# A change to a kernel

A Trainium2 kernel in raw Bass. Each change is traced through the code before it is run; then its result is given, and at the end why.

## The inputs

From the reference program:

~~~python
D_MODEL = 1024
BATCH = 1
SEQ = 512
DEPTH = 1
HEAD_DIM = 64
MOBA_HEADS = 8
MOBA_WIDTH = MOBA_HEADS * HEAD_DIM
MOBA_BLOCK = 256
MOBA_TOPK = 3
MOBA_Q_BLOCK = 64
ALIBI_MAX = 8.0
GLA_HEADS = 4
GLA_DK = 64
GLA_DV = 128
GLA_KEY_WIDTH = GLA_HEADS * GLA_DK
GLA_VAL_WIDTH = GLA_HEADS * GLA_DV
GLA_GATE_RANK = 16
GLA_GATE_TAU = 16.0
GLA_CHUNK = 64
MIX_WIDTH = MOBA_WIDTH + GLA_VAL_WIDTH
PROJ_WIDTH = 3 * MOBA_WIDTH + 2 * GLA_KEY_WIDTH + 2 * GLA_VAL_WIDTH + GLA_GATE_RANK
N_EXPERTS = 32
TOP_K = 4
D_EXPERT = D_MODEL
SWIGLU_ALPHA = 1.702
SWIGLU_LIMIT = 7.0
MOE_ROW_BLOCK = 128
PLE_DIM = 256
EPS = 1e-6
kernel_name = 'hybrid_moba_gla_moe_ple'
_drawn_inputs = setup_inputs
def setup_inputs(seed: int = 0) -> dict:
    key = jax.random.key(seed)
    ks = jax.random.split(key, 19)
    L = DEPTH
    def nrm(k, shape, scale):
        return jax.random.normal(k, shape, jnp.float32) * scale
    return {
        'x': nrm(ks[0], (BATCH, SEQ, D_MODEL), 1.0),
        'p': nrm(ks[1], (DEPTH, BATCH, SEQ, PLE_DIM), 1.0),
        'g_mix': 1.0 + nrm(ks[2], (L, D_MODEL), 0.01),
        'w_in': nrm(ks[3], (L, D_MODEL, PROJ_WIDTH), D_MODEL ** -0.5),
        'w_gla_gate': nrm(ks[4], (L, GLA_GATE_RANK, GLA_KEY_WIDTH), GLA_GATE_RANK ** -0.5),
        'b_gla_gate': nrm(ks[5], (L, GLA_KEY_WIDTH), 0.1),
        'g_gla_norm': 1.0 + nrm(ks[6], (L, GLA_DV), 0.01),
        'w_out': nrm(ks[7], (L, MIX_WIDTH, D_MODEL), MIX_WIDTH ** -0.5),
        'g_ffn': 1.0 + nrm(ks[8], (L, D_MODEL), 0.01),
        'w_router': nrm(ks[9], (L, D_MODEL, N_EXPERTS), D_MODEL ** -0.5),
        'b_router': nrm(ks[10], (L, N_EXPERTS), 0.01),
        'w1': nrm(ks[11], (L, N_EXPERTS, D_MODEL, 2 * D_EXPERT), D_MODEL ** -0.5),
        'b1': nrm(ks[12], (L, N_EXPERTS, 2 * D_EXPERT), 0.01),
        'w2': nrm(ks[13], (L, N_EXPERTS, D_EXPERT, D_MODEL), D_EXPERT ** -0.5),
        'b2': nrm(ks[14], (L, N_EXPERTS, D_MODEL), 0.01),
        'w_ple_gate': nrm(ks[15], (L, D_MODEL, D_MODEL), D_MODEL ** -0.5),
        'w_ple_proj': nrm(ks[16], (L, PLE_DIM, D_MODEL), PLE_DIM ** -0.5),
        'g_ple': 1.0 + nrm(ks[17], (L, D_MODEL), 0.01),
        'g_final': 1.0 + nrm(ks[18], (D_MODEL,), 0.01),
    }
def setup_inputs(seed=0):
    import zlib
    import numpy as np
    out = dict(_drawn_inputs(seed))
    spreads = {}
    factors = {'g_gla_norm': 12.562,
     'b1': 25.215,
     'b2': 96.544,
     'g_ple': 200.0,
     'g_final': 199.029,
     'g_mix': 2.981,
     'g_ffn': 11.529,
     'b_router': 13.264}
    for name, (base, spread) in spreads.items():
        noise = np.random.default_rng([zlib.crc32(name.encode()), seed]).standard_normal(out[name].shape)
        drawn = base * np.exp(spread * noise) if base else spread * noise
        out[name] = __import__('jax').numpy.asarray(drawn.astype(out[name].dtype))
    for name, factor in factors.items():
        out[name] = (out[name] * factor).astype(out[name].dtype)
    return out
~~~

## The kernel

This version passes the check below. Parts that the changes do not touch are left out, as marked.

~~~python
from contextlib import ExitStack
import concourse.bass as bass
from concourse import mybir
F32 = mybir.dt.float32
I32 = mybir.dt.int32
U32 = mybir.dt.uint32
U8 = mybir.dt.uint8
F32R = mybir.dt.float32r
ALU = mybir.AluOpType
ACT = mybir.ActivationFunctionType
AX = mybir.AxisListType
P = 128
SEQ = 512
D = 1024
NT = SEQ // P
NC = D // P
# ... lines 17 to 22 left out
NE = 32
TOPK = 4
CAP = 96
# ... lines 26 to 33 left out
NK = 12
WRING = 6
HRING = 4
# ... lines 37 to 42 stand in the diff
    with ctx:
        def sb(name, shape, dt=F32):
            return ctx.enter_context(nc.sbuf_tensor(name, shape, dt))
        def sem(name):
            return ctx.enter_context(nc.semaphore(name))
        f_rows = nc.dram_tensor("f_rows", (SEQ + CAP, D), F32, kind="Internal").ap()
        y_sums = nc.dram_tensor("y_sums", (NZ * CAP, D), F32, kind="Internal").ap()
# ... lines 50 to 54 left out
        _, HL = scope(("skip3", [P, 8192], F32), ("HL", [P, HRING, 2, 2048], F32R))
        W = sb("W", [P, 24576])
# ... lines 57 to 71 left out
        kraw = in_w(19456, 2, SEQ)
        G = in_w(20480, 2, SEQ)
        eG = in_w(21504, 2, SEQ)
# ... lines 75 to 81 stand in the diff
        b2s = actT[:].rearrange("p c n -> p (c n)")[CAP:P, 3 * D:4 * D]
        YR = actT[:].rearrange("p c n -> p (c n)")[0:CAP, 3 * D:4 * D]
        ident = sb("ident", [P, P])
        before = sb("before", [P, P])
# ... lines 86 to 88 left out
        tok = sb("tok", [P, NT + 1])
# ... lines 90 to 124 left out
        gcol = sb("gcol", [CAP, 1])
# ... lines 126 to 141 left out
        pleo = wst[:, 1, :, :].rearrange("p a b -> p (a b)").rearrange("p (t n) -> p t n", t=NT)
# ... lines 143 to 153 left out
        ohJ = M[:, 1024:2560].rearrange("p (a j) -> p a j", j=CAP)
        xcmp = M[:, 1024:1024 + NEXTRA * NE].rearrange("p (b e) -> p b e", b=NEXTRA)
        full, has, Jm = (M[:, a:a + NT * NE].rearrange("p (t e) -> p t e", t=NT) for a in (3424, 3552, 3680))
        oh_tok = M[:, 4640:5152].rearrange("p (a e) -> p a e", e=NE)
        BB, _, HIDr, HIDTh, HIDTl, T1, T2, SIG, XG, XTh, XTl, W45, _, sel = scope(
# ... lines 159 to 179 left out
        gple = actf[:, 0:D]
# ... lines 181 to 186 left out
        ps = ctx.enter_context(nc.psum_tensor("ps", [P, 8, 512], F32))
# ... lines 188 to 190 left out
        bias_in = sem("bias_in")
# ... lines 192 to 196 left out
        ple_ld = sem("ple_ld")
# ... lines 198 to 229 left out
        rg_ready = sem("rg_ready")
# ... lines 231 to 257 left out
        ft_out = sem("ft_out")
# ... lines 259 to 264 left out
        oh_ready = sem("oh_ready")
        tok_done = sem("tok_done")
        tab_ready = sem("tab_ready")
# ... lines 268 to 274 left out
        pp_out = sem("pp_out")
        ple_scaled = sem("ple_scaled")
# ... lines 277 to 283 left out
        bb_hi = sem("bb_hi")
# ... lines 285 to 287 left out
        w_hi = sem("w_hi")
        w_lo = sem("w_lo")
        piece_used = sem("piece_used")
# ... lines 291 to 298 left out
        gffn_in = sem("gffn_in")
# ... lines 300 to 304 left out
        slot_gates_out = sem("slot_gates_out")
        gcol_ready = sem("gcol_ready")
# ... lines 307 to 313 left out
        gple_in = sem("gple_in")
# ... lines 315 to 335 left out
        slope = [2.0 ** (-8.0 * (h + 1) / MH) for h in range(MH)]
        dbase = [0, 128, 384, 768]
        def first_block(b):
# ... lines 339 to 349 stand in the diff
            if s < 4:
                return b * 32 + (16 if k < WRING else 32)
            return b * 32 + (0 if k < WRING else 16)
        def load_chunk(sp, b, k, e, slot=None):
# ... lines 354 to 358 left out
                src = w1[0, bass.ds(e, 1), c:c + 256, n:n + 1024]
            slot = k % WRING if slot is None else slot
            sp.dma_start(w_slot(slot).rearrange("p (c n) -> p c n", c=2),
                         src.rearrange("o (c p) n -> p (o c) n", p=P)).then_inc(w_in_s[slot], 16)
        def load_expert(sp, b, e, before_e):
            for k in range(NK):
                sp.wait_ge(w_lo, b * NK + (k - 7))
                load_chunk(sp, b, k, before_e if k in (4, 5) else e)
        def load_gate(sp, b, g):
            sp.dma_start(w_slot(2 + g).rearrange("p (c n) -> p c n", c=2),
                         w_ple_gate[0, 256 * g:256 * (g + 1), :].rearrange("(c p) n -> p c n", p=P)).then_inc(w_in_s[2 + g], 16)
        def tail_parts(t):
            return [(0, D)] if t < NT - 1 else [(0, 512), (512, D)]
# ... lines 372 to 375 left out
        def _(sp):
# ... lines 377 to 379 left out
            sp.dma_start(vraw[8:16, :], g_ffn[0].rearrange("(c p) -> c p", p=P)).then_inc(vec_in, 16)
# ... lines 381 to 388 left out
            sp.dma_start(y_sums.rearrange("(i r) n -> r i n", r=CAP), zero.unsqueeze(1).to_broadcast([CAP, NZ, D])).then_inc(y_zeroed, 16)
            sp.dma_start(f_rows[SEQ:, :], zero).then_inc(y_zeroed, 16)
            wo_v = w_out[0].rearrange("(c p) n -> p c n", p=P)
            for n in range(2):
                if n == 0:
# ... lines 394 to 402 stand in the diff
            sp.wait_ge(s_done, NT * MH)
            for k in range(2, 4):
                load_chunk(sp, 0, k, 0)
            sp.wait_ge(wo_done, 2 * NT - 1)
            sp.dma_start(wpp, w_ple_proj[0].rearrange("(c p) n -> p c n", p=P)).then_inc(ple_ld, 16)
            sp.dma_start(prow, p[0, 0].rearrange("(t p) n -> p t n", p=P)).then_inc(ple_ld, 16)
            sp.wait_ge(lg_done, NT)
            for r in range(4):
                sp.dma_start(b1raw[r * NE:(r + 1) * NE, :], b1[0, :, r * 512:(r + 1) * 512]).then_inc(bias_in, 16)
            sp.dma_start(b2s, b2[0]).then_inc(b2_in, 16)
            for k in range(6, 10):
                sp.wait_ge(w_lo, k - 5)
# ... lines 415 to 419 left out
            sp.dma_start(gple, g_ple[0].partition_broadcast(P)).then_inc(gple_in, 16)
            load_expert(sp, 1, 1, 0)
            sp.wait_ge(tab_ready, 1)
# ... lines 423 to 429 left out
            for k in (4, 5):
                sp.wait_ge(w_lo, (n + NE) * NK + (k - 11))
                load_chunk(sp, n + NE, k, last_e, k - 4)
            for g in range(4):
                sp.wait_ge(w_lo, (n + NE) * NK + (g - 5))
# ... lines 435 to 441 stand in the diff
            sp.dma_start(gfin, g_final.partition_broadcast(P)).then_inc(gfin_in, 16)
            for t in range(NT):
# ... lines 444 to 448 left out
        def _(pool):
# ... lines 450 to 461 left out
            pool.dma_start(b_all[:], b_router[0].partition_broadcast(P)).then_inc(small_in, 16)
# ... lines 463 to 514 left out
            pool.tensor_tensor(asked[:], tok[0:1, 0:1], tok[0:1, 0:1], ALU.add).then_inc(x_asked, 1)
# ... lines 516 to 524 left out
                                        compute_op=ALU.add).then_inc(y_added, 16)
            def add_block(b):
                pool.wait_ge(yr_out, 2 * b + 2)
# ... lines 528 to 542 stand in the diff
                    gather(NE + 1 + i)
                    add_block(NE - 1 + i)
            pool.wait_ge(w_lo, (n + NE) * NK - 1)
            pool.tensor_tensor(held[:], tok[0:1, 0:1], tok[0:1, 0:1], ALU.add).then_inc(blocks_done, 1)
# ... lines 547 to 552 left out
        def _(act):
# ... lines 554 to 557 left out
            for g in range(NC):
                act.wait_ge(proj, g + 1)
                act.activation(aTh[:, g], ps[:, g % 4], ACT.Copy, scale=vc[:, g:g + 1]).then_inc(proj_out, 1)
                if g == 3:
                    act.wait_ge(vec_in, 80)
                    act.activation(wagh[:], wag[:], ACT.Copy).then_inc(wag_hi, 1)
            def upper(i):
                act.wait_ge(wst_in[0], 16 * (i + 1))
                for k in range(4):
# ... lines 567 to 572 left out
                    act.activation(PWh[:, 2 * k:2 * k + 2], wst[:, 0, 2 * k:2 * k + 2], ACT.Copy).then_inc(p_hi, 1)
            def evac(g, dst, scale=1.0):
                act.wait_ge(proj, g + 1)
                act.activation(dst, ps[0:dst.shape[0], g % 4], ACT.Copy, scale=scale).then_inc(proj_out, 1)
# ... lines 577 to 609 left out
            for hp in range(2):
                act.wait_ge(proj, GRP["ktok"] + hp + 1)
                act.activation(ktok[:, :, hp * P:(hp + 1) * P], ps[:, (GRP["ktok"] + hp) % 4].rearrange("p (t f) -> p t f", t=NT),
                               ACT.Copy).then_inc(proj_out, 1)
# ... lines 614 to 617 left out
            for t in range(NT):
                g = GRP["r"] + t
                act.wait_ge(proj, g + 1)
                if t >= 1:
                    act.wait_ge(rg_ready, t)
                else:
                    act.wait_ge(gla_kq, 6)
                act.activation(rg[:, t], ps[:, g % 4], ACT.Copy).then_inc(sig_r, 1)
                act.activation(tmpG[:, 0], ps[:, g % 4], ACT.Sigmoid).then_inc(proj_out, 1)
# ... lines 627 to 631 left out
            def pt_copy(u):
# ... lines 633 to 636 left out
                act.activation(PTs[:, u % 2, 0:n], ps[:, 6 + u % 2, 0:n], ACT.Copy).then_inc(pt_out, 1)
# ... lines 638 to 647 left out
            for t in range(NT):
# ... lines 649 to 666 left out
                act.activation(actT[:, 0:4, t * P:(t + 1) * P], ps[:, 2].rearrange("p (c q) -> p c q", c=4), ACT.Copy).then_inc(tm_out, 1)
                if t >= 1:
                    store_f(t - 1)
            def split_hi(b, k, tail_k=None):
                if tail_k is not None:
                    act.wait_ge(w_in_s[k - 4], b * 32 + 16)
                    act.wait_ge(piece_used, b * NK + (k - 9))
                    act.activation(HL[:, k % HRING, 0], w_slot(k - 4), ACT.Copy).then_inc(w_hi, 1)
                    return
                act.wait_ge(w_in_s[k % WRING], landed(b, k))
                if not first_block(b) or k >= 4:
                    act.wait_ge(piece_used, chunks_before(b, k))
                act.activation(HL[:, k % HRING, 0], w_slot(k), ACT.Copy).then_inc(w_hi, 1)
            for k in range(4):
                split_hi(0, k)
            h_square(NT - 1)
            store_f(NT - 1)
            for c in range(2):
                act.wait_ge(pt2_done, c + 1)
# ... lines 686 to 691 stand in the diff
            def ple_square(t):
                act.wait_ge(pp_done, t + 1)
                act.activation(pleo[:, t], ple_rows(t), ACT.Square, accum_out=ss[:, 7:8]).then_inc(pp_ss, 1)
            def ple_scale(t):
                act.wait_ge(pp_rs, t + 1)
                act.activation(pleo[:, t], ple_rows(t), ACT.Copy, scale=rstd[:, 5:6]).then_inc(pp_out, 1)
            def move_out(b, h):
                act.wait_ge(th_done, b * 2 + (h + 1))
                act.activation(HIDTh[:, 4 * h:4 * h + 4], ps[:, 2 * h, 0:4 * CAP].rearrange("p (f j) -> p f j", f=4),
                               ACT.Copy).then_inc(hth_out, 1)
            def sigmoid(b, h):
                act.wait_ge(glu_min, b * 2 + (h + 1))
                act.activation(SIG[:], T1[:], ACT.Sigmoid, scale=ALPHA).then_inc(sig_done, 1)
            def split_x(b):
                act.wait_ge(xt_done, b + 1)
                if not first_block(b):
                    act.wait_ge(piece_used, chunks(b - 1, 9))
                act.activation(halves(XTh[:]), ps[:, 6:8, 0:4 * CAP], ACT.Copy).then_inc(xh_ready, 1)
            def choose_bias(b):
                if first_block(b):
                    act.wait_ge(pair_ready, 1)
                else:
# ... lines 714 to 722 stand in the diff
                    act.activation(YR[:, i * 512:(i + 1) * 512], ps[0:CAP, 4 + i], ACT.Copy, scale=gcol[:]).then_inc(yr_out, 1)
            def expert_block(b, second=False):
                split_hi(b, 0)
                split_x(b)
                split_hi(b, 1)
                sigmoid(b - 1, 1)
                split_hi(b, 2)
                choose_bias(b)
                split_hi(b, 3)
                split_hi(b, 4)
                move_out(b - 1, 1)
                for k in range(5, 8):
                    split_hi(b, k)
                sigmoid(b, 0)
                split_hi(b, 8)
                split_hi(b, 9)
                store_y(b - 1, chunks(b, 5), second)
# ... lines 740 to 768 stand in the diff
            act.wait_ge(tab_ready, 1)
            n = extra_count(act)
            with act.Fori(0, n + (NE - 2)) as i:
                expert_block(i + 2)
            sigmoid(n + (NE - 1), 1)
            split_hi(n + NE, 4, 0)
            move_out(n + (NE - 1), 1)
            split_hi(n + NE, 5, 0)
            def gate_hi(g):
                act.wait_ge(w_in_s[2 + g], (n + NE) * 32 + (16 if g < 2 else 0))
                act.wait_ge(piece_used, (n + NE) * NK + (g - 3))
                act.activation(HL[:, (2 + g) % HRING, 0], w_slot(2 + g), ACT.Copy).then_inc(w_hi, 1)
            for g in range(3):
                gate_hi(g)
            act.wait_ge(piece_used, (n + NE) * NK)
            act.wait_ge(y_added, (n + (NE - 1)) * 16)
            for i in range(2):
                act.activation(YR[:, i * 512:(i + 1) * 512], ps[0:CAP, 4 + i], ACT.Copy).then_inc(last_out, 1)
# ... lines 787 to 793 left out
            def h2_turned(t):
                for i in range(2):
# ... lines 796 to 798 left out
                    act.activation(h2Th[:, t % 2, 4 * i:4 * i + 4], ps[:, 6 + i].rearrange("p (c q) -> p c q", c=4), ACT.Copy).then_inc(h2h_out, 1)
            h2_turned(0)
            for t in range(NT):
# ... lines 802 to 804 left out
                for i, (lo, hi) in enumerate(tail_parts(t)):
# ... lines 806 to 808 left out
                    act.activation(SG[:, t % 2, lo:hi], ps[:, a:a + 2].rearrange("p a n -> p (a n)")[:, lo:hi], ACT.Sigmoid).then_inc(gm_sig, 1)
# ... lines 810 to 813 left out
        def _(pe):
# ... lines 815 to 831 left out
            pe.wait_ge(at_lo, NC)
# ... lines 833 to 888 left out
            def turn_h(t, i):
                pe.wait_ge(h_ready, 2 * t + i + 1)
                if i == 0:
                    pe.wait_ge(om_out, min(t + 2, NT))
                else:
                    pe.wait_ge(on_ready, min(t + 2, NT))
                for c in range(4):
                    last = pe.transpose(ps[:, i, c * P:(c + 1) * P], H[:, t, (4 * i + c) * P:(4 * i + c + 1) * P], ident[:])
                last.then_inc(ft_done, 1)
# ... lines 898 to 900 left out
            def router(t):
                pe.wait_ge(ft_out, 2 * t + 2)
                pe.wait_ge(wr_ready, 1)
                for c in range(NC):
                    last = pe.matmul(ps[:, 3, 0:NE], actT[:, c, t * P:(t + 1) * P], wr[:, c], start=(c == 0), stop=(c == NC - 1))
                last.then_inc(lg_done, 1)
# ... lines 907 to 910 left out
            for t in range(NT):
# ... lines 912 to 914 left out
                if t >= 2:
                    pe.wait_ge(ft_out, 2 * t - 2)
# ... lines 917 to 976 left out
            A = NT * TOPK
            A3 = A - TOPK
            T3 = NT - 1
            for c in range(NC):
                mix_out(T3, 0, c)
            pe.wait_ge(mk_ready, 1)
            pe.matmul(ps[:, 7, 0:T3 * NE], ones[:], PX[:, 0:T3], start=True, stop=False)
            pe.matmul(ps[:, 7, 0:T3 * NE], before[:], Mk[:, 0:T3], start=False, stop=True).then_inc(rank_done, 1)
            for c in range(NC):
# ... lines 986 to 1009 stand in the diff
                    pe.wait_ge(pp_out, t - 1)
                for n in range(2):
                    for c in range(2):
                        last = pe.matmul(ps[:, a + n], pT[:, c, t * P:(t + 1) * P], wpp[:, c, n * 512:(n + 1) * 512],
                                         start=(c == 0), stop=(c == 1))
                last.then_inc(pp_done, 1)
# ... lines 1016 to 1018 left out
            def gate_tables():
                pe.wait_ge(gate_oh, 1)
                pe.wait_ge(pp_out, NT)
                for a in range(A):
                    last = pe.matmul(ps[0:CAP, 5, 0:NBLK + NEXTRA], ohJ[:, a, :], tables[:, a, :], start=(a == 0), stop=(a == A - 1))
                last.then_inc(slot_gates, 1)
                pe.wait_ge(gd_ready, 1)
                for t in range(NT):
                    last = pe.transpose(ps[:, 4, t * P:(t + 1) * P], wide[:, t], ident[:])
                last.then_inc(gt_done, 1)
            def turn_x(b):
                pe.wait_ge(xg_in, b * 16 + 16)
                for c in range(NC):
                    last = pe.transpose(ps[:, 6 + c // 4, (c % 4) * CAP:(c % 4 + 1) * CAP], XG[:, c * P:(c + 1) * P], ident[0:CAP, 0:CAP])
                last.then_inc(xt_done, 1)
            def w1_chunk(b, k):
                h, s = k // 6, k % HRING
                pe.wait_ge(w_lo, chunks(b, k))
                if k == 0:
                    pe.wait_ge(xl_ready, b + 1)
                for cc in range(2):
                    c = 2 * (k % 6) + cc
                    for xt, part in ((XTh, 0), (XTh, 1), (XTl, 0)):
# ... lines 1042 to 1048 stand in the diff
                if first_block(b):
                    pe.wait_ge(bb_ready, BB_PARTS)
                if not first_block(b):
                    pe.wait_ge(htl_out, b * 2)
                for part in range(2):
                    for r in (2, 3, 0, 1):
                        rows = slice(r * NE, (r + 1) * NE)
                        last = pe.matmul(ps[0:CAP, r], sel[rows, :], BB[rows, part * 512:(part + 1) * 512], start=(r >= 2 and part == 0),
                                         stop=(r < 2 and part == 1))
                last.then_inc(b1_done, 1)
            def w2_chunk(b, h, j, k, ready):
                s = k % HRING
                pe.wait_ge(w_lo, ready)
                if j == 0:
                    pe.wait_ge(htl_out, b * 2 + (h + 1))
                    if h == 0 and first_block(b):
                        pe.wait_ge(gt_out, 1)
                    elif h == 0:
                        pe.wait_ge(yr_out, b * 2)
                for ff in range(2):
                    f = 4 * h + 2 * j + ff
                    for ht, part in ((HIDTh, 0), (HIDTh, 1), (HIDTl, 0)):
                        for n in range(2):
                            last = pe.matmul(ps[0:CAP, 4 + n], ht[:, f], HL[:, s, part, ff * 1024 + n * 512:ff * 1024 + (n + 1) * 512],
                                             start=(f == 0 and ht is HIDTh and part == 0), stop=(f == NC - 1 and ht is HIDTl))
                last.then_inc(piece_used, 1)
            def turn_hidden(b, h):
                pe.wait_ge(hid_ready, b * 2 + (h + 1))
# ... lines 1077 to 1112 stand in the diff
                expert_block(i + 1)
            turn_hidden(n + (NE - 1), 1)
            pe.wait_ge(b2_in, 16)
            for j in range(2):
                w2_chunk(n + (NE - 1), 1, j, 4 + j, (n + NE) * NK + (j - 1))
# ... lines 1118 to 1157 left out
        def _(dve):
# ... lines 1159 to 1168 left out
            dve.tensor_scalar(ss[:, 0:NT], ss[:, 0:NT], 1.0 / D, EPS, ALU.mult, ALU.add).then_inc(x_rstd, 1)
            dve.wait_ge(rstd_ready, 1)
            for t in range(NT):
                dve.tensor_scalar(xs[:, t], H[:, t], rstd[:, t:t + 1], None, ALU.mult).then_inc(xs_ready, 1)
# ... lines 1173 to 1176 left out
            dve.tensor_tensor(wr[:], wr[:], vc[:, 8:16].unsqueeze(2).to_broadcast([P, NC, NE]), ALU.mult).then_inc(wr_ready, 1)
            for g in range(NC):
                dve.wait_ge(proj_out, g + 1)
                dve.scalar_tensor_tensor(out=aTl[:, g], in0=ps[:, g % 4], scalar=vc[:, g:g + 1], in1=aTh[:, g].bitcast(F32),
                                         op0=ALU.mult, op1=ALU.subtract).then_inc(at_lo, 1)
# ... lines 1182 to 1195 left out
            for hp in range(2):
                dve.tensor_tensor_scan(G[:, hp], keep, G[:, hp], 0.0, ALU.mult, ALU.add).then_inc(g_ready, 1)
# ... lines 1198 to 1205 left out
            for h in range(GH):
                lo = 64 * (h % 2)
                dve.tensor_tensor(qz[lo:lo + 64, h], qraw[lo:lo + 64, h // 2], eG[lo:lo + 64, h // 2], ALU.mult).then_inc(gla_kq, 1)
            dve.wait_ge(eg_neg, 1)
            for hp in range(2):
                dve.tensor_tensor(kd[:, hp], kraw[:, hp], tmpG[:, hp], ALU.mult).then_inc(gla_kq, 1)
            rest(2)
            dve.wait_ge(dg_exp, 1)
            for hp in range(2):
                dve.tensor_tensor(ktail[:, hp], ktail[:, hp], kraw[:, hp], ALU.mult).then_inc(kt_ready, 1)
# ... lines 1216 to 1219 left out
            for c in range(7):
# ... lines 1221 to 1223 left out
                for hp in range(2):
                    dve.scalar_tensor_tensor(out=st[:, c + 1, hp], in0=st[:, c, hp], scalar=eG[:, hp, c * GC + GC - 1:c * GC + GC],
                                             in1=ps[:, bank, at + hp * P:at + (hp + 1) * P], op0=ALU.mult, op1=ALU.add).then_inc(st_ready, 1)
            rest(5)
            for t in range(NT):
                dve.wait_ge(proj_out, GRP["r"] + t + 1)
                dve.wait_ge(sig_r, t + 1)
                dve.tensor_tensor(rg[:, t], rg[:, t], tmpG[:, 0], ALU.mult).then_inc(rg_ready, 1)
# ... lines 1232 to 1239 left out
            def ffn_rows(t):
                dve.wait_ge(h_rs, t + 1)
                if t == 0:
                    dve.wait_ge(gffn_in, 16)
# ... lines 1244 to 1259 left out
            for t in range(NT):
# ... lines 1261 to 1265 left out
                for h in range(MH):
# ... lines 1267 to 1270 left out
                    dve.scalar_tensor_tensor(out=Pm[:, u % 4, 0:n], in0=dist[:, dbase[t]:dbase[t] + n], scalar=slope[h],
                                             in1=ps[:, 4 + h % 2, 0:n], op0=ALU.mult, op1=ALU.add).then_inc(s_masked, 1)
# ... lines 1273 to 1276 left out
                    if h == 4:
                        dve.wait_ge(go_sq, t + 1)
                        link(dve.tensor_reduce(ssg[:], ON.rearrange("p (h v) -> p h v", h=GH), AX.X, ALU.add))
                        dve.tensor_scalar(ssg[:], ssg[:], 1.0 / P, EPS, ALU.mult, ALU.add).then_inc(go_ss, 1)
                    if h == 5:
# ... lines 1282 to 1284 left out
                        dve.wait_ge(rg_ready, NT)
                        dve.tensor_tensor(ON, ON, rg[:, t], ALU.mult).then_inc(on_ready, 1)
# ... lines 1287 to 1297 left out
                dve.tensor_tensor(OMS.rearrange("p (h v) -> p h v", h=MH), ps[:, 0].rearrange("p (h v) -> p h v", h=MH),
                                  rinv[:, t * MH:(t + 1) * MH].unsqueeze(2).to_broadcast([P, MH, HD]), ALU.mult).then_inc(om_out, 1)
                if t >= 1:
                    ffn_turned(t - 1)
            def rest_x(b):
                dve.wait_ge(xh_ready, b + 1)
                dve.tensor_tensor(halves(XTl[:]), ps[:, 6:8, 0:4 * CAP], halves(XTh[:]).bitcast(F32), ALU.subtract).then_inc(xl_ready, 1)
            def split_lo(b, k, ready=None):
                dve.wait_ge(w_hi, chunks(b, k) if ready is None else ready)
                dve.tensor_tensor(HL[:, k % HRING, 1], w_slot(k if ready is None else k - 4), HL[:, k % HRING, 0].bitcast(F32), ALU.subtract).then_inc(w_lo, 1)
            def clamp(b, h):
                if h == 0:
                    dve.wait_ge(b1_done, b + 1)
                else:
                    dve.wait_ge(piece_used, chunks(b, 9))
# ... lines 1313 to 1318 left out
            def swiglu(b, h):
                dve.wait_ge(moe_step, b * 4 + (2 * h + 1))
                dve.wait_ge(glu_min, b * 2 + (h + 1))
                dve.scalar_tensor_tensor(out=T2[:], in0=T2[:], scalar=1.0, in1=T1[:], op0=ALU.add, op1=ALU.mult).then_inc(moe_step, 1)
                dve.wait_ge(moe_step, b * 4 + (2 * h + 2))
                dve.wait_ge(sig_done, b * 2 + (h + 1))
                if not first_block(b):
                    dve.wait_ge(th_done, b * 2 + (2 * h - 1))
                dve.tensor_tensor(HIDr[:, h * 512:(h + 1) * 512], T2[:], SIG[:], ALU.mult).then_inc(hid_ready, 1)
            def rest_hidden(b, h):
                dve.wait_ge(hth_out, b * 2 + (h + 1))
                dve.tensor_tensor(HIDTl[:, 4 * h:4 * h + 4], ps[:, 2 * h, 0:4 * CAP].rearrange("p (f j) -> p f j", f=4),
                                  HIDTh[:, 4 * h:4 * h + 4].bitcast(F32), ALU.subtract).then_inc(htl_out, 1)
# ... lines 1332 to 1340 left out
            def expert_block(b):
                split_lo(b, 0)
                clamp(b - 1, 1)
                rest_x(b)
                split_lo(b, 1)
                swiglu(b - 1, 1)
                for k in range(2, 5):
                    split_lo(b, k)
                rest_hidden(b - 1, 1)
                split_lo(b, 5)
                second_half(b)
            A = NT * TOPK
            A3 = A - TOPK
            T3 = NT - 1
# ... lines 1355 to 1365 left out
            def ranks(t0, t1, src):
# ... lines 1367 to 1372 left out
                dve.tensor_tensor(ohJ[:, a], it_j[:].unsqueeze(1).to_broadcast([P, a.stop - a.start, CAP]),
                                  Js[:, a].unsqueeze(2).to_broadcast([P, a.stop - a.start, CAP]), ALU.is_equal).then_inc(oh_ready, 1)
            dve.wait_ge(pair_ready, 2)
            link(experts_of(0, T3))
            for t in range(T3):
                ins = dve.tensor_tensor(PX[:, t + 1], PX[:, t], Mk[:, t], ALU.add)
                if t < T3 - 1:
                    link(ins)
# ... lines 1381 to 1393 stand in the diff
            ffn_rows(T3)
            logits(T3)
            experts_of(T3, NT).then_inc(mk_ready, 1)
            dve.wait_ge(mk_ready, 2)
            dve.tensor_tensor(PX[:, NT], PX[:, T3], Mk[:, T3], ALU.add).then_inc(mk_ready, 1)
            token_rows(T3, NT)
# ... lines 1400 to 1406 left out
            dve.wait_ge(tok_done, 1)
# ... lines 1408 to 1414 left out
            link(dve.tensor_tensor(gate[:], ex4[:], s4[:].unsqueeze(2).to_broadcast([P, NT, TOPK]), ALU.mult))
            link(dve.tensor_scalar(extra[:], cnt[:], CAP + 0.5, None, ALU.is_gt))
            for j in range(2, MAXFULL + 1):
# ... lines 1418 to 1428 stand in the diff
            link(dve.tensor_tensor(xcmp, it_b[:, 0:NEXTRA].unsqueeze(2).to_broadcast([P, NEXTRA, NE]),
                                   xend[:].unsqueeze(1).to_broadcast([P, NEXTRA, NE]), ALU.is_ge))
# ... lines 1431 to 1439 left out
            link(dve.scalar_tensor_tensor(out=Jm, in0=full, scalar=-float(CAP), in1=Jm, op0=ALU.mult, op1=ALU.add))
            link(dve.tensor_tensor(has, has, xbase[:].unsqueeze(1).to_broadcast([P, NT, NE]), ALU.mult))
            link(dve.tensor_tensor(has, has, full, ALU.add))
            link(dve.tensor_tensor(has, has, it_b[:, 0:NE].unsqueeze(1).to_broadcast([P, NT, NE]), ALU.add))
            for src, dst in ((has, Bs), (Jm, Js)):
                for t in range(NT):
                    pr = dve.tensor_tensor(prod[:, t * TOPK:(t + 1) * TOPK], oh[:, t * TOPK:(t + 1) * TOPK],
# ... lines 1447 to 1452 stand in the diff
            for t in range(NT):
                a = slice(t * TOPK, (t + 1) * TOPK)
                pr = dve.tensor_scalar(tables[:, a, NBLK:NBLK + NEXTRA], tables[:, a, NE:NBLK], tok[:, t:t + 1], None, ALU.mult)
            link(pr)
# ... lines 1457 to 1476 stand in the diff
            dve.tensor_copy(last_slot[:, 0:1], row_of[:, bass.ds(n + (NE - 1), 1)]).then_inc(last_ready, 1)
            dve.tensor_copy(last_slot[:, 1:2], slot_gate[:, bass.ds(n + (NE - 1), 1)]).then_inc(last_ready, 1)
            with dve.Fori(0, n + (NE - 1)) as i:
                expert_block(i + 1)
            clamp(n + (NE - 1), 1)
            swiglu(n + (NE - 1), 1)
            split_lo(n + NE, 4, (n + NE) * NK - 1)
            rest_hidden(n + (NE - 1), 1)
            dve.wait_ge(tok_row_ready, 1)
            dve.wait_ge(last_ready, 2)
            dve.tensor_scalar(slot_tok, tok_row, last_slot[:, 0:1], last_slot[:, 1:2], ALU.is_equal, ALU.mult).then_inc(slot_tok_ready, 1)
            split_lo(n + NE, 5, (n + NE) * NK)
            def gate_lo(g):
                dve.wait_ge(w_hi, (n + NE) * NK + (g + 1))
# ... lines 1491 to 1494 left out
            def add_last(t):
                dve.wait_ge(y_tile, t + 1)
                ins = dve.tensor_tensor(H[:, t], H[:, t], ps[:, Y_BANK[t]:Y_BANK[t] + 2].rearrange("p a n -> p (a n)"), ALU.add)
                ins.then_inc(y_tile_out, 1)
            def rest_h2(t):
                for i in range(2):
                    dve.wait_ge(h2h_out, 2 * t + i + 1)
                    dve.tensor_tensor(h2Tl[:, t % 2, 4 * i:4 * i + 4], ps[:, 6 + i].rearrange("p (c q) -> p c q", c=4),
                                      h2Th[:, t % 2, 4 * i:4 * i + 4].bitcast(F32), ALU.subtract).then_inc(h2l_out, 1)
            def tail(t):
# ... lines 1505 to 1511 stand in the diff
                dve.wait_ge(h3_ss, t + 1)
                if t < NT - 1:
                    mean(6, sst[:, t:t + 1]).then_inc(h3_ms, 1)
                else:
                    link(mean(7, sst[:, t:t + 1]))
                    dve.wait_ge(h3_ss, t + 2)
                    dve.scalar_tensor_tensor(out=ss[:, 6:7], in0=sst[:, t + 1:t + 2], scalar=1.0 / D, in1=ss[:, 7:8],
                                             op0=ALU.mult, op1=ALU.add).then_inc(h3_ms, 1)
# ... lines 1520 to 1522 left out
                dve.scalar_tensor_tensor(out=OUTB[:, t % 2], in0=H[:, t], scalar=rstd[:, 6:7], in1=gfin, op0=ALU.mult,
                                         op1=ALU.mult).then_inc(o_ready, 1)
# ... lines 1525 to 1534 stand in the diff
            for t in range(2, NT):
                add_sums(t)
                add_last(t)
# ... lines 1538 to 1562 left out
~~~

## The check

Each version is built for the chip and then run in the instruction-level simulator with its race detector on. The run must end, and the outputs must be finite and agree with the reference within bounds. A version can fail by a data race, a semaphore race, a deadlock, NaN or inf, wrong values, a read of memory that it has not written, or a refusal by the build. The simulator fills memory that was never written with NaN and refuses most reads of bytes that still belong to an earlier tile.

## Change 1, to the kernel above

~~~diff
--- before.py
+++ after.py
@@ -37,6 +37,8 @@
 PLE = 256
 NZ = -(-(SEQ + CAP) // CAP)
 XT_AT = 8192
+FIRST = [0, 1, 2, 3, 8, 9, 6, 7, 10, 11]
+GPARTS = 4
 def hybrid_layer(nc, x, p, g_mix, w_in, w_gla_gate, b_gla_gate, g_gla_norm, w_out, g_ffn, w_router, b_router,
                  w1, b1, w2, b2, w_ple_gate, w_ple_proj, g_ple, g_final, out):
     ctx = ExitStack()
@@ -75,7 +77,7 @@
         tmpG = in_w(22528, 2, SEQ)
         ktok = in_w(23552, NT, 256)
         ktail = in_w(14336, 2, SEQ)
-        gffn = W[:, 18432:19456]
+        gffn = W[:, 22528:23552]
         H = sb("H", [P, NT, D])
         actT = sb("actT", [P, NC, SEQ])
         b1raw = actT[:].rearrange("p c n -> p (c n)")[:, 0:512]
@@ -339,11 +341,11 @@
             return isinstance(b, int) and b == 0
         def chunks(b, k):
             if first_block(b):
-                return k + 1 if k < 4 else k - 1
+                return FIRST.index(k) + 1
             return b * NK + (k - 1)
         def chunks_before(b, k):
             if first_block(b):
-                return {6: 3, 7: 4, 8: 1, 9: 2, 10: 5, 11: 6}[k]
+                return chunks(b, {6: 2, 7: 3, 8: 0, 9: 1, 10: 6, 11: 7}[k])
             return b * NK + (k - 5)
         def landed(b, k):
             s = k % WRING
@@ -394,9 +396,10 @@
                     sp.wait_ge(p_lo, 24)
                 else:
                     sp.wait_ge(proj, NGRP)
-                    sp.dma_start(gffn, g_ffn[0].partition_broadcast(P)).then_inc(gffn_in, 16)
                     for t in range(NT):
                         sp.dma_start(H[:, t], x[0, t * P:(t + 1) * P, :]).then_inc(x_back, 16)
+                    sp.wait_ge(rg_ready, NT)
+                    sp.dma_start(gffn, g_ffn[0].partition_broadcast(P)).then_inc(gffn_in, 16)
                 sp.dma_start(wst[:, n], wo_v[:, :, n * 512:(n + 1) * 512]).then_inc(wst_in[n], 16)
             for k in range(2):
                 load_chunk(sp, 0, k, 0)
@@ -435,7 +438,7 @@
                 load_gate(sp, n + NE, g)
             sp.wait_ge(y_added, (n + (NE - 1)) * 16)
             sp.wait_ge(piece_used, (n + (NE - 1)) * NK + 8)
-            sp.wait_ge(ple_scaled, NT)
+            sp.wait_ge(ple_scaled, GPARTS * NT)
             for t in range(NT):
                 sp.dma_start(acc(t), y_sums[t * P:(t + 1) * P, :]).then_inc(acc_in[t], 16)
             sp.wait_ge(w_lo, (n + NE) * NK + (-1))
@@ -528,15 +531,20 @@
                 if b > 0:
                     pool.wait_ge(y_added, 16 * b)
                 add_rows(row_of[:, b:b + 1])
-            pool.wait_ge(gple_in, 16)
-            pool.wait_ge(pp_out, NT)
-            for t in range(NT):
-                pool.tensor_tensor(pleo[:, t], pleo[:, t], gple, ALU.mult).then_inc(ple_scaled, 1)
+            def scale_ple(i):
+                t, w = i // GPARTS, D // GPARTS
+                n = slice((i % GPARTS) * w, (i % GPARTS + 1) * w)
+                if i == 0:
+                    pool.wait_ge(gple_in, 16)
+                    pool.wait_ge(pp_out, NT)
+                pool.tensor_tensor(pleo[:, t, n], pleo[:, t, n], gple[:, n], ALU.mult).then_inc(ple_scaled, 1)
             for b in range(NE - 1):
                 if b + 2 == NE:
                     pool.wait_ge(tab_ready, 1)
                 gather(b + 2)
                 add_block(b)
+                if 2 <= b < 2 + GPARTS * NT:
+                    scale_ple(b - 2)
             n = extra_count(pool)
             for i in range(NEXTRA):
                 with pool.If(n > i):
@@ -686,6 +694,9 @@
                 act.activation(pT[:, c], ps[:, 4 + c], ACT.Copy).then_inc(pt2_out, 1)
             act.wait_ge(e_in, 1)
             act.activation(ex4[:], ex4[:], ACT.Exp).then_inc(e_out, 1)
+            act.activation(gcol[:], tok[0:CAP, 0:1], ACT.Sigmoid).then_inc(gcol_ready, 1)
+            act.wait_ge(bias_in, 64)
+            act.activation(BB[:, 0:512], b1raw, ACT.Copy).then_inc(bb_hi, 1)
             def ple_rows(t):
                 a = 2 + 2 * (t % 2)
                 return ps[:, a:a + 2].rearrange("p a n -> p (a n)")
@@ -714,9 +725,10 @@
                     act.wait_ge(b1_done, b)
                 act.activation(sel[:], pair[:, bass.ds(b, 1)].to_broadcast([P, CAP]), ACT.Copy).then_inc(sel_ready, 1)
             def store_y(b, used, second=False):
+                act.wait_ge(gcol_ready, b + 1)
                 act.activation(gcol[:], slot_gate[:, bass.ds(b, 1)], ACT.Copy).then_inc(gcol_ready, 1)
                 act.wait_ge(piece_used, used)
-                act.wait_ge(gcol_ready, b + 1)
+                act.wait_ge(gcol_ready, b + 2)
                 if not second:
                     act.wait_ge(y_added, b * 16)
                 for i in range(2):
@@ -740,29 +752,28 @@
                 split_hi(b, 10)
                 move_out(b, 0)
                 split_hi(b, 11)
+            split_x(0)
             ple_square(0)
-            split_x(0)
+            choose_bias(0)
             ple_scale(0)
-            choose_bias(0)
             ple_square(1)
+            split_hi(0, 8)
             ple_scale(1)
-            act.wait_ge(bias_in, 64)
-            act.activation(BB[:, 0:512], b1raw, ACT.Copy).then_inc(bb_hi, 1)
             ple_square(2)
+            split_hi(0, 9)
             ple_scale(2)
             split_hi(0, 6)
+            split_hi(0, 7)
             ple_square(3)
+            sigmoid(0, 0)
             ple_scale(3)
-            split_hi(0, 7)
             act.wait_ge(slot_gates, 1)
             act.activation(slot_gate[:], ps[0:CAP, 5, 0:NBLK + NEXTRA], ACT.Copy).then_inc(slot_gates_out, 1)
             act.wait_ge(gt_done, 1)
             act.activation(GT, ps[CAP:P, 4], ACT.Copy).then_inc(gt_out, 1)
+            move_out(0, 0)
             act.wait_ge(slot_gates_out, 1)
-            sigmoid(0, 0)
-            for k in range(8, 11):
-                split_hi(0, k)
-            move_out(0, 0)
+            split_hi(0, 10)
             split_hi(0, 11)
             with act.Fori(1, 2) as b:
                 expert_block(b, True)
@@ -986,24 +997,33 @@
                 if c == 5:
                     turn_h(T3, 0)
                 mix_out(T3, 1, c)
-            turn_h(T3, 1)
-            router(T3)
-            pe.wait_ge(ple_ld, 32)
-            for c in range(2):
+            def slot_tokens(a0, a1):
+                for a in range(a0, a1):
+                    last = pe.matmul(ps[0:CAP, 0, 0:NE], ohJ[:, a, :], oh_tok[:, a, :], start=(a == 0), stop=(a == A - 1))
+                if a1 == A:
+                    last.then_inc(tok_done, 1)
+            def turn_ple(c):
                 for t in range(NT):
                     last = pe.transpose(ps[:, 4 + c, t * P:(t + 1) * P], prow[:, t, c * P:(c + 1) * P], ident[:])
                 last.then_inc(pt2_done, 1)
+            pe.wait_ge(oh_ready, 1)
+            pe.wait_ge(ft_out, 2 * T3 + 1)
+            slot_tokens(0, 3)
+            turn_h(T3, 1)
+            slot_tokens(3, 5)
+            router(T3)
+            slot_tokens(5, 11)
             pe.wait_ge(mk_ready, 2)
             pe.matmul(ps[:, 6, 0:NE], ones[:], PX[:, T3], start=True, stop=False)
             pe.matmul(ps[:, 6, 0:NE], before[:], Mk[:, T3], start=False, stop=True).then_inc(rank_done, 1)
             pe.wait_ge(mk_ready, 3)
             pe.matmul(ps[:, 7, T3 * NE:NT * NE], ones[:], PX[:, NT], start=True, stop=True).then_inc(rank_done, 1)
-            pe.wait_ge(oh_ready, 1)
-            for a in range(A):
-                if a == A3:
-                    pe.wait_ge(oh_ready, 2)
-                last = pe.matmul(ps[0:CAP, 0, 0:NE], ohJ[:, a, :], oh_tok[:, a, :], start=(a == 0), stop=(a == A - 1))
-            last.then_inc(tok_done, 1)
+            slot_tokens(11, A3)
+            pe.wait_ge(ple_ld, 32)
+            turn_ple(0)
+            pe.wait_ge(oh_ready, 2)
+            slot_tokens(A3, A)
+            turn_ple(1)
             def ple_tile(t):
                 a = 2 + 2 * (t % 2)
                 if t >= 2:
@@ -1042,7 +1062,7 @@
                         for n in range(2):
                             last = pe.matmul(ps[0:CAP, 2 * h + n], xt[:, c], HL[:, s, part, cc * 1024 + n * 512:cc * 1024 + (n + 1) * 512],
                                              start=(h == 0 and c == 0 and xt is XTh and part == 0),
-                                             stop=(h == 1 and c == NC - 1 and xt is XTl))
+                                             stop=(h == 1 and k == (7 if first_block(b) else 9) and cc == 1 and xt is XTl))
                 last.then_inc(piece_used, 1)
             def add_b1(b):
                 pe.wait_ge(sel_ready, b + 1)
@@ -1077,36 +1097,45 @@
                 for f in range(4):
                     last = pe.transpose(ps[:, 2 * h, f * CAP:(f + 1) * CAP], HIDr[:, (4 * h + f) * P:(4 * h + f + 1) * P], ident[0:CAP, 0:CAP])
                 last.then_inc(th_done, 1)
-            def expert_block(b, first=False):
+            def expert_block(b):
                 w1_chunk(b, 0)
-                if first:
-                    ple_tile(2)
                 w1_chunk(b, 1)
-                if not first:
-                    turn_hidden(b - 1, 1)
+                turn_hidden(b - 1, 1)
                 w1_chunk(b, 2)
                 turn_x(b + 1)
                 w1_chunk(b, 3)
-                if first:
-                    ple_tile(3)
-                    pe.wait_ge(pp_out, NT - 1)
                 add_b1(b)
-                if not first:
-                    for j in range(2):
-                        w2_chunk(b - 1, 1, j, 4 + j, chunks(b, 4 + j))
+                for j in range(2):
+                    w2_chunk(b - 1, 1, j, 4 + j, chunks(b, 4 + j))
                 w1_chunk(b, 6)
-                if first:
-                    gate_tables()
                 w1_chunk(b, 7)
                 turn_hidden(b, 0)
                 w1_chunk(b, 8)
                 w1_chunk(b, 9)
                 w2_chunk(b, 0, 0, 10, chunks(b, 10))
                 w2_chunk(b, 0, 1, 11, chunks(b, 11))
+            def first_expert():
+                w1_chunk(0, 0)
+                ple_tile(2)
+                w1_chunk(0, 1)
+                w1_chunk(0, 2)
+                turn_x(1)
+                w1_chunk(0, 3)
+                ple_tile(3)
+                pe.wait_ge(pp_out, NT - 1)
+                add_b1(0)
+                w1_chunk(0, 8)
+                gate_tables()
+                w1_chunk(0, 9)
+                turn_hidden(0, 0)
+                w1_chunk(0, 6)
+                w1_chunk(0, 7)
+                w2_chunk(0, 0, 0, 10, chunks(0, 10))
+                w2_chunk(0, 0, 1, 11, chunks(0, 11))
             pe.wait_ge(row_ready, 2)
             turn_x(0)
             ple_tile(1)
-            expert_block(0, True)
+            first_expert()
             pe.wait_ge(tab_ready, 1)
             n = extra_count(pe)
             with pe.Fori(0, n + (NE - 1)) as i:
@@ -1381,13 +1410,14 @@
                 else:
                     ins.then_inc(mk_ready, 1)
             split_lo(0, 0)
+            split_lo(0, 1)
             token_rows(0, T3)
             add_mix(T3, 0)
             dve.wait_ge(rank_done, 1)
             link(dve.tensor_copy(Jm[:, 0:T3], ps[:, 7, 0:T3 * NE].rearrange("p (t e) -> p t e", t=T3)))
             ranks(0, T3, Jm)
             half_turned(T3, 0, 2 * T3 + 1)
-            split_lo(0, 1)
+            split_lo(0, 2)
             add_mix(T3, 1, 4)
             half_turned(T3, 1, 2 * T3 + 2)
             ffn_mean(T3)
@@ -1418,11 +1448,10 @@
                 link(dve.scalar_tensor_tensor(out=extra[:], in0=cnt[:], scalar=j * CAP + 0.5, in1=extra[:], op0=ALU.is_gt, op1=ALU.add))
             link(dve.tensor_tensor_scan(xend[:], ones[:, 0:NE], extra[:], 0.0, ALU.mult, ALU.add))
             dve.wait_ge(x_asked, 1)
-            split_lo(0, 2)
-            rest_x(0)
             split_lo(0, 3)
             dve.wait_ge(bb_hi, 1)
             dve.tensor_tensor(BB[:, 512:D], b1raw, BB[:, 0:512].bitcast(F32), ALU.subtract).then_inc(bb_ready, 1)
+            rest_x(0)
             link(dve.tensor_tensor(xbase[:], xend[:], extra[:], ALU.subtract))
             link(dve.tensor_tensor(xbase[:], xbase[:], it_b[:, 0:NE], ALU.subtract))
             link(dve.tensor_scalar(xbase[:], xbase[:], float(NE - 1), None, ALU.add))
@@ -1447,6 +1476,7 @@
                                            src[:, t:t + 1].to_broadcast([P, TOPK, NE]), ALU.mult)
                 link(pr)
                 link(dve.tensor_reduce(dst[:], prod, AX.X, ALU.add))
+            split_lo(0, 8)
             gates = gate[:].rearrange("p t k -> p (t k)").unsqueeze(2)
             link(dve.tensor_tensor(tables[:, :, 0:NBLK], it_b[:, 0:NBLK].unsqueeze(1).to_broadcast([P, A, NBLK]),
                                    Bs[:].unsqueeze(2).to_broadcast([P, A, NBLK]), ALU.is_equal))
@@ -1457,20 +1487,20 @@
             link(dve.tensor_tensor(tables[:, :, 0:NBLK], tables[:, :, 0:NBLK], gates.to_broadcast([P, A, NBLK]), ALU.mult))
             dve.tensor_tensor(ohJ, it_j[:].unsqueeze(1).to_broadcast([P, A, CAP]), Js[:].unsqueeze(2).to_broadcast([P, A, CAP]),
                               ALU.is_equal).then_inc(gate_oh, 1)
-            split_lo(0, 6)
+            split_lo(0, 9)
             link(dve.tensor_tensor(prod, oh, gates.to_broadcast([P, A, NE]), ALU.mult))
             dve.tensor_reduce(Gd, prod.rearrange("p (t k) e -> p t e k", k=TOPK), AX.X, ALU.add).then_inc(gd_ready, 1)
             link(dve.tensor_tensor(has[:, 0], pair[:, 0:NE], it_b[:, 0:NE], ALU.mult))
             link(dve.tensor_reduce(own[:], has[:, 0], AX.X, ALU.add))
             link(dve.tensor_scalar(pair[:, NE:NBLK], tabf[:, NE:NBLK], own[:, 0:1], None, ALU.is_equal))
+            split_lo(0, 6)
             clamp(0, 0)
+            swiglu(0, 0)
             split_lo(0, 7)
+            rest_hidden(0, 0)
             dve.wait_ge(slot_gates_out, 1)
             rows_from(slot_gate[:, NBLK:NBLK + NEXTRA], row_of[:, NE:NBLK]).then_inc(tab_ready, 1)
-            swiglu(0, 0)
-            for k in range(8, 11):
-                split_lo(0, k)
-            rest_hidden(0, 0)
+            split_lo(0, 10)
             split_lo(0, 11)
             n = extra_count(dve)
             dve.wait_ge(slot_gates_out, 1)
@@ -1505,7 +1535,7 @@
                 for i, (lo, hi) in enumerate(tail_parts(t)):
                     dve.wait_ge(gm_sig, t + i + 1)
                     if t == 0:
-                        dve.wait_ge(ple_scaled, NT)
+                        dve.wait_ge(ple_scaled, GPARTS * NT)
                     link(dve.tensor_tensor(SG[:, t % 2, lo:hi], SG[:, t % 2, lo:hi], pleo[:, t, lo:hi], ALU.mult))
                     dve.tensor_tensor(H[:, t, lo:hi], H[:, t, lo:hi], SG[:, t % 2, lo:hi], ALU.add).then_inc(h3_ready, 1)
             def last_norm(t):
@@ -1525,10 +1555,10 @@
             gate_lo(0)
             add_sums(0)
             gate_lo(1)
+            add_last(0)
             add_sums(1)
-            add_last(0)
+            rest_h2(0)
             gate_lo(2)
-            rest_h2(0)
             gate_lo(3)
             add_last(1)
             rest_h2(1)
~~~

### Trace

1. Hunks in order.
 - `FIRST`/`GPARTS` constants are added.
 - `gffn` moves from W[18432:19456] to W[22528:23552], the bytes of `tmpG`.
 - `chunks`/`chunks_before` follow the order 0,1,2,3,8,9,6,7,10,11 for block 0.
 - SP loads `gffn` after `rg_ready >= NT`.
 - `ple_scaled` counts to 16 at SP and DVE; Pool scales `pleo` in 16 quarter pieces inside its block loop.
 - ACT gains an early Sigmoid into `gcol` (one more `gcol_ready`), and the `bb_hi` copy moves earlier. `store_y` waits shift by one. ACT's first expert is reordered.
 - PE: `slot_tokens` splits the bank 0 accumulation, `turn_ple` moves, the `stop` condition changes, and `first_expert` replaces `first=True`.
 - DVE: `split_lo(0, ..)`, `rest_x(0)`, `swiglu(0, 0)`, `rest_hidden(0, 0)` are reordered; in the tail `add_last`/`rest_h2` move.

2. `gffn` on the bytes of `tmpG`: does the load hit a live tile? SP waits `rg_ready, NT`. That comes from `dve.tensor_tensor(rg[:, t], rg[:, t], tmpG[:, 0], ALU.mult)`, the printed last reader of tmpG[:, 0], and each multiply also follows ACT's Sigmoid write through `proj_out`. The earlier `kd` reads of tmpG precede it on DVE. `ktok` starts at 23552, where `gffn` ends. If HL occupies W[8192:24576], as its scope with a skip of 8192 and 16384 columns suggests, the new bytes lie in HL slot 3 part 1. That is written by `split_lo(0, 3)`, after `ffn_rows(T3)` in DVE's code, and the old bytes are in slot 2 part 1, whose `split_lo(0, 2)` now comes earlier. The move fits the new order.

3. The HL ring for block 0. Order: chunks 0,1,2,3,8,9,6,7,10,11; HL slots 0,1,2,3,0,1,2,3,2,3. `split_hi(0, 8)` waits `piece_used >= chunks(0,0) = 1`; chunk 9 waits 2; chunk 6 waits chunks(0,2)=3; chunk 7 waits 4; chunk 10 waits chunks(0,6)=7; chunk 11 waits 8. PE's `first_expert` issues 0,1,2,3,8,9,6,7, so the counts name the right pieces. `w_lo` follows the same order on DVE: 0,1,2,3,8,9,6,7,10,11. HL is consistent.

4. The other ring, the raw weight slots `k % WRING`, with WRING = 6: chunk 6 in slot 0, 7 in slot 1, 8 in slot 2, 9 in slot 3, 10 in slot 4, 11 in slot 5. Refills of block 0 are guarded by `for k in range(6, 10): sp.wait_ge(w_lo, k - 5)`: chunk 6 after w_lo 1 (chunk 0 split), 7 after 2, 8 after 3, 9 after 4. These hold, since the first four splits are unchanged. The next refill is `load_expert(sp, 1, 1, 0)`, whose guard `sp.wait_ge(w_lo, b * NK + (k - 7))` the diff leaves alone.

5. That guard by hand, b = 1.
 - k = 0: waits w_lo >= 5, then writes slot 0. Under the old order the fifth split was chunk 6, exactly slot 0's tenant. Now the fifth is chunk 8, in slot 2. Chunk 6 is seventh.
 - k = 1: waits 6, writes slot 1. The sixth split is now chunk 9; chunk 7, slot 1's tenant, is eighth.
 - k = 2: waits 7, slot 2; chunk 8 was fifth, safe.
 - k = 3: waits 8, slot 3; chunk 9 was sixth, safe.
 So does anything else hold expert 1's chunk 0 until chunk 6 has been split?

6. Candidates. ACT reads slot 0 in `split_hi(0, 6)` after `ple_scale(2)`, and DVE reads it again in `split_lo(0, 6)` through `w_slot(k ...)`. Between DVE's `split_lo(0, 8)` (w_lo = 5) and `split_lo(0, 6)` stand the table builds, `split_lo(0, 9)`, the `prod` multiply, the `Gd` reduction and the `pair` lines, so the window is long. In SP's stream, before `load_expert`, are the `gple` load and lines 415 to 419, left out. `sp.wait_ge(tab_ready, 1)` stands only after `load_expert`. Signals that could free the printed destinations, such as `bb_ready` for b1raw under `gple` or `pp_done` for the PLE operands, are all reached before `split_lo(0, 6)` and do not imply it. Even `gd_ready` and `gt_done` come from work ahead of that split. Nothing printed orders the load after those reads; the hidden lines might, but cannot be assumed to.

7. The consequence. SP may issue w1 of expert 1 into slot 0 while ACT or DVE still has to read chunk 6 of expert 0 there: a DMA write against an engine read with no ordering. `w_lo >= 5` also no longer implies that `split_hi(0, 6)` has waited for `w_in_s[0]` 32. The Trainium skill's DMA page says two DMAs on one queue are not ordered except by waiting on the completion semaphore, and that two in flight sharing one semaphore can satisfy a wait early. Chunk 7 in slot 1 has the same trouble.

8. Deadlock in the new order? ACT's `split_hi(0, 8)` needs piece_used 1: PE's `w1_chunk(0, 0)` needs `xl_ready` from `rest_x(0)`, which needs `split_x(0)` and `bb_hi`, both earlier on ACT. `ple_tile(2)` needs pp_out 1, given by `ple_scale(0)`. `split_hi(0, 7)` needs piece 4, `w1_chunk(0, 3)`. `sigmoid(0, 0)` needs `clamp(0, 0)`, after `add_b1(0)`, which needs pp_out 3; that is `ple_scale(2)`, earlier. `gate_tables` needs pp_out 4, after the sigmoid; neither the clamp nor the splits before it wait for `gate_tables`. No cycle in the printed lines.

9. PSUM. `slot_tokens` accumulates in bank 0 after `ft_out >= 2*T3+1` frees the turned half; interleaved work uses banks 1, 3, 6, 7 and 4, so the open group's bits in bank 0 survive the other `start=True`. `oh_ready >= 2` stands before A3..A. In `first_expert`, chunks 8, 9 add into banks 2, 3 after `add_b1`, while `clamp(0, 0)` reads the first half. `stop` now falls on k = 7 for block 0, matching the last issued piece.

10. Remaining places. `gcol_ready` has one early increment and `store_y` waits b+1 before overwriting and b+2 after, consistent. Pool's pieces cover t = 0..3 in quarters at b = 2..17, below the last b = 30, giving 16 = GPARTS*NT. The tail reorder keeps `add_last(0)` ahead of `rest_h2(0)`. Who wrote `tok` before ACT's Sigmoid is left out.

11. Weighing: the HL ring was re-derived for the new order, but the raw slot guard in `load_expert` still counts splits in the old one. SP can overwrite slots 0 and 1 before chunks 6 and 7 are read. The data race is expected first; wrong values would stem from the same load. Only an unseen wait at 415 to 419 could save it. Forecast: failure by a data race.

Verdict before the run: it fails with a data race (chance of passing: 12 in 100).

### Result

The version failed with a data race.

~~~text
RaceCondition: Single-core race (core 0)
WRITE(W) without proper synchronization with prior op READ(W) which is Activation instruction #180, but this WRITE is only synchronized with Activation instructions through #176. The current op is SDMA packets on HWDGE queue of SP (qSPDynamicHW) engines 0,1,2,3,4,5,6,7,8,9,10,11,12,13,14,15 (#42 on engine 0).
Prior Instruction I-1496 : ACT Activation wait:S[piece_used]>=3 out=[dt.float32r@HL_set+8192:[[16384, 128], [1, 2048]]] in=[dt.float32@W_set:[[24576, 128], [1, 2048]], 0, 1, 0] func=ActivationFunctionType.Copy  update:S[w_hi]++1
Current Instruction I-113 :  SP DMACopy wait:S[w_lo]>=5 out=[dt.float32@W_set:[[24576, 128], [1024, 2], [1, 1024]]] in=[dt.float32@in_w1_dram_set+2097152:[[2048, 128], [262144, 2], [1, 1024]]] queue=qSPDynamicHW mode=Copy oob_is_err=True cce_op=AluOpType.bypass single_packet=False ant_dge_precooked=True  update:S[w_slot_in0]+=16
~~~

## Trying a fix

Step 5 found it: I-113 is `load_expert(sp, 1, 1, 0)` at k = 0, waiting `w_lo` 5 and writing raw slot 0; I-1496 is `split_hi(0, 6)`, waiting `piece_used` 3. Chunk 6 is split seventh and chunk 7 eighth, so slots 0 and 1 need 7 and 8.

~~~diff
--- before.py
+++ after.py
@@ -365,5 +365,6 @@
         def load_expert(sp, b, e, before_e):
             for k in range(NK):
-                sp.wait_ge(w_lo, b * NK + (k - 7))
+                after_first = isinstance(b, int) and b == 1 and k < WRING
+                sp.wait_ge(w_lo, chunks(0, k + WRING) if after_first else b * NK + (k - 7))
                 load_chunk(sp, b, k, before_e if k in (4, 5) else e)
         def load_gate(sp, b, g):
~~~

The waits for k = 0 to 5 become 7, 8, 5, 6, 9, 10, the split counts of chunks 6 to 11, so both the ACT and DVE reads of each slot precede its refill. Splits seven and eight need nothing that SP issues later in its printed stream, so no deadlock is expected. Later blocks keep their counts. The remaining risk is a second fault hidden by the first, among the reordered tables, the tail or the `gffn` bytes. Chance of passing: 77 in 100.

The patched version passed the check.

The run confirms that the new waits order the refills of slots 0 and 1 in the simulator; the patched version was not run on a chip. The patch cures the fault and keeps the new order of the pieces. Its lower counts for k = 2 and 3, now 5 and 6, cannot bind, since SP has already waited for 8; the load at k = 2 therefore follows split eight, where its own count was 7 before the patch.

## Why change 1 failed

The deciding rule comes from the code: where `w_lo` alone guards a refill, the count waited for must be at least that of the split freeing its slot. Before the change the fifth and sixth splits were chunks 6 and 7, so `b * NK + (k - 7)` named the right tenants of slots 0 and 1. A chip could be harmed too: by the Trainium skill's DMA page a DMA is held only by the issuing sequencer's semaphore wait, so expert 0's weights could be replaced before use.

The trace in hindsight. Step 5 decided it; step 4 supports it. Step 6 is false in one part: it says `gt_done` comes "from work ahead of that split". `gate_tables` waits `pp_out, NT`, which is `ple_scale(3)`, issued on ACT after `split_hi(0, 6)` and `sigmoid(0, 0)`; that sigmoid waits `glu_min`, likely from `clamp(0, 0)`, which follows `split_lo(0, 6)` on DVE. So `gt_done` would have implied ACT's read of slot 0, and likely DVE's, the latter resting on left-out lines. The conclusion stands, since no printed wait puts that work before the load. The first run settles the doubt over the left-out SP lines: they do not order the pair. Step 7's second worry, `w_in_s[0]` counted by two loads, was not reported.

To carry over. When a change reorders the pieces counted by one semaphore, recompute every wait on that count, including unchanged loaders of a second ring with a different modulus, and check which piece each number now stands for.
